# A change to a kernel

A Trainium2 kernel in raw Bass. Each change is traced through the code before it is run; then its result is given, and at the end why.

## The inputs

From the reference program:

~~~python
D_MODEL = 1024
BATCH = 1
SEQ = 512
DEPTH = 2
MIX_WIDTH = D_MODEL
MLA_WIDTH = D_MODEL // 2
SGU_WIDTH = D_MODEL // 4
POOL_WIDTH = D_MODEL // 4
MLA_HEADS = 4
V_HEAD = MLA_WIDTH // MLA_HEADS
QK_NOPE = 64
QK_ROPE = 32
QK_HEAD = QK_NOPE + QK_ROPE
Q_LORA = D_MODEL // 4
KV_LORA = D_MODEL // 8
ROPE_THETA = 10000.0
Q_BLOCK = 128
SGU_HEADS = 4
SGU_HEAD_DIM = SGU_WIDTH // SGU_HEADS
CHUNK = 128
POOL_WINDOWS = (2, 4, 8, 16)
POOL_GROUPS = len(POOL_WINDOWS)
POOL_GROUP_DIM = POOL_WIDTH // POOL_GROUPS
IN_WIDTH = Q_LORA + KV_LORA + QK_ROPE + 2 * SGU_WIDTH + POOL_WIDTH
FFN_HIDDEN = -(-8 * D_MODEL // (3 * 256)) * 256
EPS = 1e-6
N_MIXERS = 3
PLE_DIM = 256
D_FF = 4 * D_MODEL
RMS_EPS = 1e-6
SC_WIDTH = 3
ATTN_HEAD_DIM = 128
ATTN_HEADS_PER_GROUP = D_MODEL // ATTN_HEAD_DIM
DILATED_PATTERNS = ((128, 1), (512, 4), (2048, 16))
N_ATTN_GROUPS = len(DILATED_PATTERNS)
ROPE_THETA_2 = 500000.0
ROPE_DIM = ATTN_HEAD_DIM // 4
D_RNN = 1280
N_LRU_BLOCKS = 10
def setup_inputs(seed=0):
    out = dict(first_inputs(seed))
    for name, value in second_inputs(seed + 1).items():
        if name != "x":
            out[name + "_2"] = value
    return out
def setup_inputs(seed=0):
    import zlib
    import numpy as np
    out = dict(_drawn_inputs(seed))
    spreads = {}
    factors = {'g_mix_norm': 3.517,
     'g_q_lat': 8.0,
     'g_kv_lat': 4.245,
     'g_q_head': 7.304,
     'g_k_head': 7.752,
     'g_sgu_v': 46.781,
     'b_spatial': 34.461,
     'g_out_mla': 19.668,
     'g_out_sgu': 25.855,
     'g_out_pool': 30.512,
     'g_ffn_norm': 6.238,
     'norm_ple_2': 64.0,
     'norm_mix_2': 8.0,
     'norm_mlp_2': 8.0,
     'attn_w_qkv_2': 8.0,
     'attn_w_o_2': 8.0,
     'ple_w_gate_2': 3.58}
    for name, (base, spread) in spreads.items():
        noise = np.random.default_rng([zlib.crc32(name.encode()), seed]).standard_normal(out[name].shape)
        drawn = base * np.exp(spread * noise) if base else spread * noise
        out[name] = __import__('jax').numpy.asarray(drawn.astype(out[name].dtype))
    for name, factor in factors.items():
        out[name] = (out[name] * factor).astype(out[name].dtype)
    return out
~~~

## The kernel

This version passes the check below. Parts that the changes do not touch are left out, as marked.

~~~python
import math
from contextlib import ExitStack, contextmanager
import numpy as np
import concourse.bass as bass
from concourse import mybir
F32 = mybir.dt.float32
F32R = mybir.dt.float32r
BF16 = mybir.dt.bfloat16
I32 = mybir.dt.int32
ACT = mybir.ActivationFunctionType
ALU = mybir.AluOpType
P = 128
# ... lines 13 to 15 left out
Q_LORA, KV_LORA, ROPE = 256, 128, 32
NOPE, QK_HEAD, V_HEAD, HEADS = 64, 96, 128, 4
# ... lines 18 to 27 left out
TOK = T // P
LOW_PIECES = 4
HALF = T // 2
LAST_TILES = [(m, slice(0, T), m) for m in range(6)] + \
    [(m, slice(h * HALF, (h + 1) * HALF), (6 if h == 0 else 0) + m - 6) for h in range(2) for m in (6, 7)]
# ... lines 33 to 37 left out
COLUMN_AT = {name: sum(n for _, n in COLUMNS[:i]) for i, (name, _) in enumerate(COLUMNS)}
N_COLUMNS = sum(n for _, n in COLUMNS)
# ... lines 40 to 90 left out
def two_pi_parts():
    parts, rest = [], 2 * math.pi
    for _ in range(3):
# ... lines 94 to 114 left out
def build(nc, a):
    ctx = ExitStack()
    with ctx:
# ... lines 118 to 134 left out
        ones = sb("ones", [P, P])
# ... lines 136 to 209 left out
        ps = ctx.enter_context(nc.psum_tensor("psum", [P, 8, T], F32))
# ... lines 211 to 219 left out
        piece_landed = [[sem(f"piece_landed{n}_{q}") for q in range(LOW_PIECES)] for n in range(PIECED)]
# ... lines 221 to 223 left out
        x_gained = sem("x_gained")
        ones_set = sem("ones_set")
# ... lines 226 to 299 left out
        def gcol(c, rows=P):
            return cols[0:rows, c:c + 1]
# ... lines 302 to 340 left out
        def _(sp):
            def piece(n, q):
                part = slice(q * SLAB // LOW_PIECES, (q + 1) * SLAB // LOW_PIECES)
# ... lines 344 to 368 left out
            for h in range(2):
                part = slice(h * HALF, (h + 1) * HALF)
# ... lines 371 to 375 left out
        def _(pool):
            pool.memset(ones[:], 1.0).then_inc(ones_set, 1)
# ... lines 378 to 385 left out
            def split_pieces(n):
                s = n % 2
                for q in range(LOW_PIECES):
                    part = slice(q * SLAB // LOW_PIECES, (q + 1) * SLAB // LOW_PIECES)
# ... lines 390 to 397 left out
            def split(s, landed, n):
                pool.wait_ge(stage_landed[s], landed)
                pool.nop(nofuse=True)
                for q in range(LOW_PIECES):
                    part = slice(q * SLAB // LOW_PIECES, (q + 1) * SLAB // LOW_PIECES)
# ... lines 403 to 405 left out
                for q in range(LOW_PIECES):
                    part = slice(q * SLAB // LOW_PIECES, (q + 1) * SLAB // LOW_PIECES)
# ... lines 408 to 443 left out
            def pieces(n, highs, lows):
                s = n % 2
                for q in highs:
                    part = slice(q * SLAB // LOW_PIECES, (q + 1) * SLAB // LOW_PIECES)
# ... lines 448 to 454 left out
                for q in lows:
                    part = slice(q * SLAB // LOW_PIECES, (q + 1) * SLAB // LOW_PIECES)
# ... lines 457 to 500 left out
        def _(pe):
# ... lines 502 to 512 left out
            def take(p, b):
                at_least(pe, drained[b], p.drain[b] + used[b])
                used[b] += 1
# ... lines 516 to 518 left out
            def rms_sum(p):
                take(p, 7)
# ... lines 521 to 523 left out
                pe.matmul(ps[:, 7, :], ones[:], W[:, ACC, :], start=True, stop=True).then_inc(summed, 1)
            def token_sum(p, b, tiles):
                take(p, b)
# ... lines 527 to 529 left out
                for c in range(TOK):
                    last = pe.matmul(ps[:, b, c:c + 1], W[:, ACC, c * P:(c + 1) * P], ones[:, 0:1], start=True, stop=True)
                last.then_inc(summed, 1)
            def spread_norm(p, b):
                take(p, b)
# ... lines 535 to 545 left out
            def first_slab(p, banks):
# ... lines 547 to 549 left out
                for m in range(2):
                    take(p, banks[m])
# ... lines 552 to 561 left out
            def second_slab(p, banks):
                for b in banks:
                    take(p, b)
# ... lines 565 to 573 left out
            def plain_slab(p, j, banks, rh=x_high, rl=x_low_part):
                pe.wait_ge(slab_split, p.slab + j + 1)
                slab_two_tiles((p.slab + j) % 2, banks, lambda b: take(p, b), rh, rl)
            def down(p, j0, slabs, hh, hl, hid0):
                def body(slot, split_at, hid_at, at, first, last):
                    pe.wait_ge(slab_split, split_at)
                    pe.wait_ge(hidden_low, hid_at)
                    for m in range(8):
                        if first:
                            take(p, m)
# ... lines 584 to 617 left out
            def out_projection(p, rh, rl, part_ready):
                j0 = KINDS[p.kind]["slabs"] - 4
                pe.wait_ge(slab_split, p.slab + j0 + 1)
                for ks in (range(0, 6), range(6, 8)):
                    for m in range(2):
                        if ks[0] == 0:
                            take(p, m)
# ... lines 625 to 639 left out
            def conv(p):
# ... lines 641 to 645 left out
                for j in range(6):
                    s = s0 + j
                    pe.wait_ge(slab_split, s + 1)
                    slab_two_tiles(s % 2, (2 * (j % 3), 2 * (j % 3) + 1), lambda b: take(p, b), x_high, x_low_part)
                out_projection(p, tiles(hh2), tiles(hl2), lambda k: pe.wait_ge(hidden_low, p.hidden + k + 1))
            def half_sum(h, squares):
                pe.wait_ge(squares_added, sums[0] + squares)
                for c in range(2):
                    at = h * HALF + c * P
                    last = pe.matmul(ps[:, 2 + h, c:c + 1], W[:, ACC, at:at + P], ones[:, 0:1], start=True, stop=True)
# ... lines 656 to 661 left out
            def last_gates(p):
                s = (p.slab + 4) % 2
                for n, (m, part, b) in enumerate(LAST_TILES[6:]):
                    take(p, b)
                    for k in range(8):
                        if (n, k) == (3, 5):
                            take(p, 2)
                            half_sum(0, 8)
                        last = triple(ps[:, b, part], *blk(s, 2 * k + m - 6), xh[:, k, part], xl[:, k, part], k == 0, k == 7)
                    last.then_inc(last_tile_done, 1)
                half_turn(0)
            def ple(p):
                pe.wait_ge(slab_split, p.slab + 1)
                pe.wait_ge(split_low, split_base_ple(p) + 2)
                s = p.slab % 2
                for m in range(8):
                    take(p, m)
                    for kk in range(2):
                        last = triple(ps[:, m, :], *blk(s, 8 * kk + m), ph[:, kk, :], pl[:, kk, :], kk == 0, kk == 1)
                    last.then_inc(tile_done if m < 7 else slab_done, 1)
                for j in range(4):
                    pe.wait_ge(slab_split, p.slab + 2 + j)
                    if j == 0:
                        take(p, 0)
                        take(p, 1)
                        for k in range(8):
                            pe.wait_ge(x_low, 8 * p.norm + k + 1)
                            for m in range(2):
                                last = triple(ps[:, m, :], *blk((p.slab + 1) % 2, 2 * k + m), xh[:, k, :], xl[:, k, :],
                                              k == 0, k == 7)
                                if k == 7:
                                    last.then_inc(tile_done if m == 0 else slab_done, 1)
                        rms_sum(p)
                        continue
                    if j == 3 and p.layer == 1:
                        last_gates(p)
                        continue
                    for m in range(2):
                        take(p, 2 * j + m)
                        for k in range(8):
                            last = triple(ps[:, 2 * j + m, :], *blk((p.slab + 1 + j) % 2, 2 * k + m), xh[:, k, :], xl[:, k, :],
                                          k == 0, k == 7)
                        last.then_inc(tile_done if m == 0 else slab_done, 1)
            def turn_rstd(p, b):
                take(p, b)
                pe.wait_ge(rstd_ready, p.sums + 1)
                for c in range(TOK):
                    last = pe.transpose(ps[:, b, c * P:(c + 1) * P], rstd[:, c * P:(c + 1) * P], ident[:])
                last.then_inc(rstd_turned, 1)
            narrow = [0]
            def turn_rstd_twice(p, b):
                take(p, b)
                pe.wait_ge(rstd_ready, p.sums + 1)
                for n in range(2 * TOK):
                    src = by_class(rstd[0:64, :])[:, n] if n < TOK else rstd[0:64, (n - TOK) * P:(n - TOK + 1) * P]
                    last = pe.transpose(ps[:, b, n * 64:(n + 1) * 64], src, ident[0:64, 0:64])
                last.then_inc(rstd_turned, 1)
            def narrow_sum(rows, at):
                n = narrow[0]
                pe.wait_ge(narrow_squares, n + 1)
                for c in range(TOK):
                    last = pe.matmul(ps[:, 6, at + c:at + c + 1], W[rows, n % 2, c * P:(c + 1) * P], ones[rows, 0:1],
                                     start=True, stop=True)
                last.then_inc(narrow_summed, 1)
                narrow[0] += 1
            def paired_sum(j):
                n = narrow[0]
                pe.wait_ge(narrow_squares, n + 1)
                sums_of = ps[:, 6, 16 + 2 * TOK * j:16 + 2 * TOK * (j + 1)].rearrange("p (e c) -> p c e", c=TOK)
                for c in range(TOK):
                    last = pe.matmul(sums_of[:, c], W[:, n % 2, c * P:(c + 1) * P], halves[:, 0:2], start=True, stop=True)
                last.then_inc(narrow_summed, 1)
                narrow[0] += 1
            def mix(p):
                L = p.layer
                s0 = p.slab
                first_slab(p, (0, 1))
                if L:
                    plain_slab(p, 1, (2, 3))
                else:
                    second_slab(p, (2, 3))
                    pe.wait_ge(ident_landed, 16)
                turn_rstd(p, 6)
                s = (s0 + 2) % 2
                pe.wait_ge(slab_split, s0 + 3)
                for c in range(TOK):
                    if c % 2 == 0:
# ... lines 749 to 762 stand in the diff
                for h in range(HEADS):
                    take(p, h % 2)
                    for kk in range(2):
                        last = triple(ps[:, h % 2, :], *blk(s, 2 * h + kk), lath[:, kk, :], latl[:, kk, :], kk == 0, kk == 1)
                    last.then_inc(tile_done, 1)
                    if h == 1:
                        take(p, 6)
                    if h >= 1:
                        narrow_sum(slice(0, QK_HEAD), TOK * (h - 1))
                for j in range(HEADS // 2):
                    take(p, 2 + j)
                    triple(ps[:, 2 + j, :], *blk(s, 8 + j), lath[:, 2, :], latl[:, 2, :], True, True).then_inc(tile_done, 1)
                    if j == 0:
                        narrow_sum(slice(0, QK_HEAD), TOK * 3)
                for c in range(TOK):
                    take(p, 4 + c % 2)
                    triple(ps[:, 4 + c % 2, :], lath[:, 2, c * P:(c + 1) * P], latl[:, 2, c * P:(c + 1) * P],
                           wh[:, s, 12 * P:16 * P], wl[:, s, 12 * P:16 * P], True, True) \
                        .then_inc(tile_done if c < 3 else slab_done, 1)
                    if c in (0, 2):
                        paired_sum(c // 2)
                def input_steps(j, steps):
                    slab = s0 + 4 if j >= 2 else s0 + 5
                    for k in steps:
                        if k == 0:
                            if j % 2 == 0:
                                pe.wait_ge(slab_split, slab + 1)
                            take(p, j)
                        last = triple(ps[:, j, :], *blk(slab % 2, 2 * k + j % 2), xh[:, k, :], xl[:, k, :], k == 0, k == 7)
                        if k == 7:
                            last.then_inc(tile_done if j % 2 == 0 else slab_done, 1)
                def spread(h):
                    b = 7 - h % 2
                    pe.wait_ge(factors_ready, L * HEADS + h + 1)
                    take(p, b)
                    for c in range(TOK):
                        last = pe.matmul(ps[0:QK_HEAD, b, c * P:(c + 1) * P], pt1[:, h, c * QK_HEAD:(c + 1) * QK_HEAD], ident[:],
                                         start=True, stop=True)
                    last.then_inc(factors_spread, 1)
                input_steps(2, range(8))
                input_steps(3, range(8))
                for h in range(HEADS):
                    spread(h)
                def gate_products():
                    pe.wait_ge(sgu_norm, L + 1)
                    for f in range(2):
                        take(p, 2 + f)
                        for c in range(TOK):
                            for e in range(2):
                                last = pe.matmul(ps[64 * e:64 * e + 64, 2 + f, c * P:(c + 1) * P],
                                                 vs[:, c, (2 * f + e) * 64:(2 * f + e) * 64 + 64], spat[:, 2 * f + e, :],
                                                 start=True, stop=True)
                        last.then_inc(z_done, 1)
                def pool_products():
                    for f in range(2):
                        take(p, 2 + f)
                        pe.wait_ge(pool_ready, 2 * L + f + 1)
                        for e in range(2):
                            last = pe.matmul(ps[64 * e:64 * e + 64, 2 + f, :], wpool[64 * e:64 * e + 64, f, :],
                                             pin[64 * e:64 * e + 64, f, 16:], start=True, stop=True)
                        last.then_inc(z_done, 1)
                between = {5: pool_products, 7: gate_products, 11: lambda: token_sum(p, 2, 2), 13: lambda: spread_norm(p, 2),
                           14: lambda: token_sum(p, 3, 2)}
                u_pairs = {0: (0, 0), 1: (0, 2), 2: (0, 4), 3: (0, 6), 4: (1, 0), 5: (1, 2), 6: (1, 4), 8: (1, 6)}
                def values(h):
                    r = TOK * h + TOK - 1
                    pe.wait_ge(drained[6 + r % 2], turned_count(p, r))
                    take(p, h % 2)
                    for kb in range(TOK):
                        last = pe.matmul(ps[:, h % 2, kb * P:], vt1[:, kb, h * V_HEAD:(h + 1) * V_HEAD],
                                         pt1[:, kb, kb * P:], start=kb == 0, stop=kb == TOK - 1)
                    last.then_inc(values_done, 1)
                steps = HEADS * TOK
                for t in range(steps + 2):
                    if t < steps:
                        h, i = divmod(t, TOK)
                        b = 4 + t % 2
                        if i == 0:
                            pe.wait_ge(head_ready, L * HEADS + h + 1)
                            fed = 7 - h % 2
                            pe.wait_ge(drained[fed], p.drain[fed] + (2 if fed == 7 else 4) + h // 2)
                        take(p, b)
# ... lines 845 to 853 left out
                    if t >= 2:
# ... lines 855 to 858 left out
                        take(p, b)
# ... lines 860 to 862 left out
                def out_part(m, parts):
                    if parts[0] == 6:
                        if m % 2 == 0:
                            pe.wait_ge(slab_split, s0 + 7 + m // 2)
                        take(p, m)
# ... lines 868 to 948 left out
            def attn(p):
# ... lines 950 to 971 left out
                for batch in range(2):
# ... lines 973 to 988 left out
                    for g in range(GROUPS):
                        for half in range(2):
# ... lines 991 to 998 left out
                            for c in range(TOK):
                                if (g, half, c) == (2, 1, 3):
                                    scores(H0 + 1, 0)
                                    exchange(H0)
                                if half == 0:
                                    take(p, 4 + c)
                                    if batch and g == 0:
                                        if c < 2:
                                            pe.wait_ge(pair_copied[c + 2], H0)
                                        else:
                                            pe.wait_ge(o_copied, H0 - 3 + c)
                                for k in range(4):
                                    kk = 4 * half + k
                                    if g == 0:
                                        la, lb = ah[:, kk, c * P:(c + 1) * P], al[:, kk, c * P:(c + 1) * P]
                                    else:
                                        la, lb = by_class(ah[:, kk, :])[:, c], by_class(al[:, kk, :])[:, c]
                                    last = triple(ps[:, 4 + c, :], la, lb, wh[:, s % 2, k * 512:(k + 1) * 512],
                                                  wl[:, s % 2, k * 512:(k + 1) * 512], kk == 0, kk == 7)
                                if half == 1 and c < 3:
                                    last.then_inc(tile_done, 1)
                            last.then_inc(slab_done, 1)
                    for j in range(BATCH_HEADS):
                        H = H0 + j
                        if j < BATCH_HEADS - 1:
                            if j:
                                scores(H + 1, 0)
                                exchange(H)
                            scores(H + 1, 1)
                            if j:
                                values_pair(H - 1, 2)
                                values_pair(H - 1, 3)
                            scores(H + 1, 2)
                            if j == 0:
                                for b in (4, 5):
                                    pe.wait_ge(drained[b], p.drain[b] + used[b])
                            turn_pair(H, 0)
                            scores(H + 1, 3)
                            turn_pair(H, 1)
                            if j == 0:
                                for b in (6, 7):
                                    pe.wait_ge(drained[b], p.drain[b] + used[b])
                            values_pair(H, 0)
                            turn_pair(H, 2)
                            values_pair(H, 1)
                            turn_pair(H, 3)
                        else:
                            values_pair(H - 1, 2)
                            values_pair(H - 1, 3)
                            exchange(H)
                    H = H0 + BATCH_HEADS - 1
                    slab = s0 + j0 + 18
                    pe.wait_ge(slab_split, slab + 1)
                    pe.wait_ge(tile_masked, TILES * (H + 1))
                    take(p, 0)
                    take(p, 1)
                    if batch == 0:
                        half_slab(slab, 0, attn_high, attn_low, range(8))
                        last_values(H)
                        half_slab(slab, 1, attn_high, attn_low, range(8))
                        pe.wait_ge(stats_used, H + 1)
                    else:
                        rh, rl = tiles(o2h), tiles(o2l)
                        half_slab(slab, 0, rh, rl, range(4), head_split)
                        half_slab(slab, 1, rh, rl, range(4))
                        last_values(H)
                        half_slab(slab, 0, rh, rl, range(4, 7), head_split)
                        half_slab(slab, 1, rh, rl, range(4, 7))
                        half_slab(slab, 0, rh, rl, (7,), head_split)
                        half_slab(slab, 1, rh, rl, (7,))
                        pe.wait_ge(stats_used, H + 1)
                        plain_slab(p, j0 + 19, (2, 3), rh, rl)
                        for b in (0, 1):
                            pe.wait_ge(pair_copied[b + 2], H + 1)
                        plain_slab(p, j0 + 20, (4, 5), rh, rl)
                        pe.wait_ge(o_copied, H + 1)
                        plain_slab(p, j0 + 21, (6, 7), rh, rl)
            def final(p):
                take(p, 3)
                half_sum(1, 10)
# ... lines 1079 to 1084 stand in the diff
                programs[p.kind](p)
        @block.scalar
        def _(act):
            step = Chain(act, act_step)
            state = dict(sq=0, sums=0, landed=0)
            reader = [None, None]
            def load(dst, src):
                act.dma_start(dst, src).then_inc(phase_landed, 16)
                state["landed"] += 16
            def square(src, rows=P, p=None, m=None):
                n = state["sq"]
                if reader[n % 2]:
                    act.wait_ge(*reader[n % 2])
                dst = W[0:rows, SQ[n % 2], :]
                if p is not None:
                    dst, src = operand(p, dst, m)
                act.activation(dst, src, ACT.Square).then_inc(squares_ready, 1)
                state["sq"] += 1
                return n
            added = [0]
            def square_tiles(sources):
                for src in sources:
                    n = square(src)
                    added[0] += 1
                    reader[n % 2] = (squares_added, added[0])
            def root(b, n, rows=P):
                state["sums"] += 1
                act.wait_ge(summed, state["sums"])
                at_least(act, rstd_ready, state["sums"] - 1)
                act.activation(W[0:rows, ROOT, :], ps[0:rows, b, :], ACT.Sqrt, scale=1.0 / n,
                               bias=gcol(COLUMN_AT["eps"], rows)).then_inc(drained[b], 1)
            def norm_square(p, m):
                n = square(None, p=p, m=m)
                added[0] += 1
                reader[n % 2] = (squares_added, added[0])
            def open_first(p):
                for m in range(DT):
                    act.wait_ge(*x_ready(p, None, m))
                    if m % 2:
                        at_least(act, x_low, m - 3)
                        act.activation(ps[:, 6 + m // 2 % 2, :], x[:, m, :], ACT.Copy, scale=gcol(p.gain + m)).then_inc(x_gained, 1)
                    act.activation(xh[:, m, :], x[:, m, :], ACT.Copy, scale=gcol(p.gain + m)).then_inc(x_scaled, 1)
                for m in range(DT):
                    at_least(act, squares_added, m - 1)
                    act.activation(ps[:, 4 + m % 2, :], x[:, m, :], ACT.Square).then_inc(squares_ready, 1)
                    state["sq"] += 1
                    added[0] += 1
                    reader[m % 2] = (squares_added, added[0])
            def open_norm(p, before, first_square):
                for m in range(DT):
                    act.wait_ge(*x_ready(p, before, m))
                    act.activation(xh[:, m, :], x[:, m, :], ACT.Copy, scale=gcol(p.gain + m)).then_inc(x_scaled, 1)
                    if m >= first_square:
                        norm_square(p, m)
            def keep_sum(p, before, m):
                act.wait_ge(*x_ready(p, before, m))
                src, order = summed_tile(p, before, m)
                act.activation(x[:, m, :], ps[:, m, :], ACT.Copy)
                act.activation(order(high_of(p, m)), src, ACT.Copy, scale=gcol(p.gain + m)).then_inc(x_scaled, 1)
            def square_sum(p, m):
                act.wait_ge(x_low, 8 * p.norm + m + 1)
                act.activation(ps[:, m, :], ps[:, m, :], ACT.Square).then_inc(squares_ready, 1)
                n = state["sq"]
                state["sq"] += 1
                added[0] += 1
                reader[n % 2] = (squares_added, added[0])
            def open_psum_norm(p, before):
                for m in range(DT + 1):
                    if m < DT:
                        keep_sum(p, before, m)
                    if m >= 1:
                        square_sum(p, m - 1)
            def split_tile(dst, src, scale=1.0):
                act.activation(dst, src, ACT.Copy, scale=scale).then_inc(split_high, 1)
            def ffn(p):
                def pair(i, f0):
                    for m in range(2):
                        act.wait_ge(drained[m], i + (p.drain[m] + 1))
                        act.activation(W[:, 4 + m, :], W[:, m, :], ACT.Silu).then_inc(act_fn, 1)
                    for m in range(2):
# ... lines 1165 to 1195 left out
            def last_gates(p):
                for n, (m, part, b) in enumerate(LAST_TILES):
# ... lines 1198 to 1229 left out
            def narrow_square(src, rows):
                n = nsq[0]
                at_least(act, narrow_summed, n - 1)
                act.activation(W[rows, n % 2, :], src, ACT.Square).then_inc(narrow_squares, 1)
# ... lines 1234 to 1237 left out
            def mix(p):
# ... lines 1239 to 1241 left out
                every, rot = slice(0, P), slice(64, 96)
# ... lines 1243 to 1266 left out
                rows = slice(0, QK_HEAD)
                for h in range(HEADS):
                    act.wait_ge(tile_done, t0 + h + 1)
                    narrow_square(ps[rows, h % 2, :], rows)
                    gain = COLUMN_AT["q_head"] + L
                    act.activation(qk1[rows, 2 * h, :], ps[rows, h % 2, :], ACT.Copy, scale=cols[rows, gain:gain + 1]) \
                        .then_inc(drained[h % 2], 1)
                for j in range(HEADS // 2):
# ... lines 1275 to 1277 left out
                    for e in range(2):
                        half = slice(NOPE * e, NOPE * (e + 1))
# ... lines 1280 to 1335 left out
            def split_after(p, n, dsts, srcs):
                for k, (dst, src) in enumerate(zip(dsts, srcs)):
# ... lines 1338 to 1395 left out
            act.activation(stat[:, 0:1], ones[:, 0:1], ACT.Square)
# ... lines 1397 to 1422 left out
        def _(dve):
# ... lines 1424 to 1577 left out
            def last_gates(p, following, run, fn0):
# ... lines 1579 to 1584 left out
                def results(h, tiles):
                    part = slice(h * HALF, (h + 1) * HALF)
# ... lines 1587 to 1602 left out
                for n, (m, part, b) in enumerate(LAST_TILES):
# ... lines 1604 to 1648 left out
            def rotate(tile, r0, signal):
                rows = slice(r0, r0 + ROPE)
                step(dve.stream_shuffle(W[rows, RSH, :], tile[rows, :], [(i + 16) % 32 for i in range(32)]))
                step(tt(W[rows, RSH, :], W[rows, RSH, :], rope[rows, 1, :], ALU.mult))
                step(tt(tile[rows, :], tile[rows, :], rope[rows, 0, :], ALU.mult))
                tt(tile[rows, :], W[rows, RSH, :], tile[rows, :], ALU.add).then_inc(signal, 1)
# ... lines 1655 to 1659 left out
            def apply(tile, gain, rs, n_signal=scaled):
                rows = tile.shape[0]
                return dve.scalar_tensor_tensor(out=tile, in0=tile, scalar=cols[0:rows, gain:gain + 1], in1=rs,
                                                op0=ALU.mult, op1=ALU.mult)
            def mix(p):
# ... lines 1665 to 1789 left out
                def scale_out(b, tiles, gain):
                    dve.wait_ge(norm_spread, 3 * L + b - 1)
                    for n, tile in enumerate(tiles):
# ... lines 1793 to 1797 left out
                def low_out(first, k0, tiles):
                    for n, tile in enumerate(tiles):
# ... lines 1800 to 1845 left out
            def attn(p):
                d = p.drain
                rows = slice(0, ROPE)
                scratch = [(W[rows, 6, :], W[rows, 7, :]), (probs[rows, 0, 0:T], probs[rows, 0, T:2 * T])]
# ... lines 1850 to 1858 left out
                def evict(part, n, b, scr, drained_at):
                    straight, crossed = scr
                    tile, rotated = qk2[:, 12 * part + n, :], qk2[rows, 12 * part + n, :]
# ... lines 1862 to 1868 left out
                    scaled_by(straight, ps[rows, b, :], rope[rows, 0, :])
                    dve.stream_shuffle(crossed, ps[rows, b, :], turned)
                    scaled_by(kept(tile), came(ps[:, b, :]), came(rstd[:])).then_inc(drained[b], 1)
                    dve.wait_ge(drained[b], drained_at)
                    step(scaled_by(crossed, crossed, rope[rows, 1, :]))
# ... lines 1874 to 1915 left out
                for e in range(2):
                    step(tt(rope[rows, e, :], rope[rows, e, :], rstd[rows, :], ALU.mult))
# ... lines 1918 to 2001 left out
def weight_stream(i):
# ... lines 2003 to 2022 left out
    def mlp(l):
        s = []
        for half in range(2):
            c = slice(half * 2048, (half + 1) * 2048)
# ... lines 2027 to 2045 left out
def columns(i):
# ... lines 2047 to 2066 left out
    return np.concatenate([parts[name] for name, _ in COLUMNS], 1)
# ... lines 2068 to 2074 left out
    eye, nothing = np.eye(32, dtype=np.float32), np.zeros((P, 32), np.float32)
# ... lines 2076 to 2103 left out
~~~

## The check

Each version is built for the chip and then run in the instruction-level simulator with its race detector on. The run must end, and the outputs must be finite and agree with the reference within bounds. A version can fail by a data race, a semaphore race, a deadlock, NaN or inf, wrong values, a read of memory that it has not written, or a refusal by the build. The simulator fills memory that was never written with NaN and refuses most reads of bytes that still belong to an earlier tile.

## Change 1, to the kernel above

~~~diff
--- before.py
+++ after.py
@@ -749,14 +749,16 @@
                         take(p, 4 + c // 2)
                     out = ps[:, 4 + c // 2, (c % 2) * 256:(c % 2) * 256 + 256]
                     for k in range(8):
+                        if c == 1 and k % 3 == 0:
+                            if k == 0:
+                                take(p, 6)
+                            narrow_sum(slice(0, P), TOK * (k // 3))
                         ha, la = xh[:, k, c * P:(c + 1) * P], xl[:, k, c * P:(c + 1) * P]
                         hb, lb = wh[:, s, k * 256:(k + 1) * 256], wl[:, s, k * 256:(k + 1) * 256]
                         last = triple(out, ha, la, hb, lb, k == 0, k == 7)
                     last.then_inc(tile_done if c < 3 else slab_done, 1)
-                    if c == 0:
-                        take(p, 6)
-                        for n, rows in enumerate([slice(0, P), slice(0, P), slice(0, P), slice(64, 96)]):
-                            narrow_sum(rows, TOK * n)
+                    if c == 1:
+                        narrow_sum(slice(64, 96), TOK * 3)
                 s = (s0 + 3) % 2
                 pe.wait_ge(slab_split, s0 + 4)
                 pe.wait_ge(split_low, split_base_mix(p) + 3)
@@ -1079,6 +1081,8 @@
                 half_turn(1)
             pe.wait_ge(ones_set, 1)
             pe.wait_ge(halves_set, 4)
+            for _ in range(18):
+                pe.matmul(ps[:, 0, 0:P], ones[:], ones[:], start=True, stop=True)
             programs = dict(mix=mix, ffn=ffn, conv=conv, mlp=mlp, ple=ple, attn=attn, final=final)
             for p in PHASES:
                 start_phase(p)
~~~

### Trace

1. Hunk one is inside `mix(p)` on PE, in the `for c in range(TOK)` loop. It removes the block after `c == 0` that did `take(p, 6)` and four `narrow_sum` calls. It puts `take(p, 6)` before `c == 1, k == 0`, three sums at `k` = 0, 3, 6, and the fourth, with `slice(64, 96)`, after the `c == 1` group. It touches bank 6, W slots 0 and 1, `narrow_squares`, `narrow_summed` and `drained[6]`. Hunk two adds 18 matmuls of `ones` by `ones` into `ps[:, 0, 0:P]` before `start_phase`.

2. Indices. TOK = 512/128 = 4. With `k % 3 == 0` over 0..7 the trips are k = 0, 3, 6, so `k // 3` is 0, 1, 2 and the columns start at 0, 4, 8. The fourth call starts at 12. The old list had full rows at 0, 4, 8 and `slice(64, 96)` at 12. `narrow[0]` still steps once per call, so W slots are 0, 1, 0, 1 and the waits are `narrow_squares` >= n+1 for the same n. All four pairs of rows and columns match.

3. Does a sum in the middle of an open group destroy it? At c = 1 `out` is bank 4, columns 256:512, and `triple` starts it at k = 0 and stops it at k = 7. Each sum uses `start=True` on bank 6. The Trainium skill on PSUM says a first matmul clears bits only in the 2 KiB bank of its output. Bank 4's bits survive, so k = 3 and k = 6 still accumulate. The c = 0 half of bank 4 is already complete when the c = 1 start clears the bits, as before. In bank 6 every matmul of these sums is complete by itself, so clearing there loses nothing.

4. Does the order of takes change? `take(p, 4)` falls at c = 0, `take(p, 6)` before c = 1, `take(p, 5)` at c = 2. That is the old sequence. `used[6]` is 1 from `turn_rstd(p, 6)` and becomes 2 here, and the wait still precedes the first sum. Bank 6 is not overwritten before its transposed rstd is drained.

5. Can the moved waits form a cycle? Formerly PE needed all four `narrow_squares` before it issued c = 1. So the ACT squares could depend on nothing later than the c = 0 `tile_done`. Now PE needs the first square at the same point and the other three at later points. ACT's `at_least(act, narrow_summed, n - 1)` asks for one sum before square 2 and two sums before square 3; PE gives them at k = 0 and k = 3. Square 2 is needed at k = 6 and square 3 after k = 7. Between these points PE waits on nothing new, so the chain advances.

6. Is any order lost? The second `tile_done` of the slab now precedes the fourth sum, while before it followed it. A reader that took only `tile_done` as proof of the fourth sum would be exposed. The sums carry `narrow_summed` as their own signal. The consumer's lines for these four sums are left out, so no such reader is visible. W slot reuse by `narrow_square` is guarded by `narrow_summed`, not by `tile_done`. The c = 2 and c = 3 signals keep their order after all four sums.

7. The warm-up matmuls. `ones` is [128, 128], already the stationary operand in `rms_sum`; as moving operand it gives 128 columns, 512 bytes of bank 0. Pool's memset increments `ones_set`, and PE waits for 1 just above the loop. The operands are written and the output is legal PSUM.

8. Does another engine touch bank 0 then? ACT's `open_first` writes banks `6 + m // 2 % 2` and `4 + m % 2`, that is 4 to 7. The table-load activation writes `stat`. DVE's opening lines are left out, but `x_gained` data lies in banks 6 and 7. The next printed users of bank 0 are PE's own slab matmuls and, after their signals, the drains.

9. Are the leftovers harmful? Each warm-up writes 128.0 with `start=True`. Matmuls complete in program order by the skill's TensorE page, so the repeated writes and the following slab are ordered on that engine. The slab's k = 0 product starts a new group and clears the bits of bank 0, so the value 128 is not added. No `used` or semaphore count moves.

10. Weighing. No certain fault appears. The riskiest change is the fourth sum now issued after the second `tile_done`; its own `narrow_summed` increment carries that order, with only the unseen consumer lines left as doubt. The starts inside the open group close by the bank separation. The forecast is that the version runs and agrees with the reference.

Verdict before the run: it passes the check (chance of passing: 88 in 100).

### Result

The version passed the check. It also gave the right result on a Trainium2 chip.

## Why change 1 passed

A near version failed with a data race:

~~~text
PsumBankConflict: PSUM bank conflict (core 0): Activation WRITE(psum) and the earlier PE WRITE(psum) both use PSUM bank 6, partitions 0-31, and nothing orders them: the earlier instruction is PE instruction #17 and engine Activation is only synchronized with PE instructions through #0.
Prior Instruction I-668 :  PE Matmult out=[dt.float32@psum_set+3072:[[4096, 128], [1, 128]]] in=[dt.float32@ones_set:[[128, 128], [1, 128]], dt.float32@ones_set:[[128, 128], [1, 128]]] start_tensor_calc=True stop_tensor_calc=True tile_size=(128, 128) tile_position=(0, 0) 
[cut]
~~~

From that version to this one:

~~~diff
--- before.py
+++ after.py
@@ -1083,5 +1083,5 @@
             pe.wait_ge(halves_set, 4)
             for _ in range(18):
-                pe.matmul(ps[:, 6, 0:P], ones[:], ones[:], start=True, stop=True)
+                pe.matmul(ps[:, 0, 0:P], ones[:], ones[:], start=True, stop=True)
             programs = dict(mix=mix, ffn=ffn, conv=conv, mlp=mlp, ple=ple, attn=attn, final=final)
             for p in PHASES:
~~~

The easiest place to break is the bank that the 18 added matmuls write. They stand before `start_phase`, after only `ones_set` and `halves_set`, and they carry no `then_inc`, so only a later PE signal can order another engine after them. ACT's `open_first` writes `ps[:, 6 + m // 2 % 2, :]` and `ps[:, 4 + m % 2, :]`, that is banks 4 to 7, and its printed lines show no wait on a PE signal. The near version wrote `ps[:, 6, 0:P]`, and its message names an Activation write against PE instruction #17 in bank 6, which is one of the 18 added matmuls, since both its operands are `ones`. The Activation line is not printed in the message; the `x_gained` write in `open_first` is the likely one. The passing version writes `ps[:, 0, 0:P]`. Bank 0 is outside 4 to 7, and its next printed use is PE's own `first_slab(p, (0, 1))` or another first phase, whose readers follow PE's signals. The rule is the PSUM page's: two engines must not use one bank and quadrant unordered.

The moved sums hold because each is made of complete matmuls in bank 6 while the open group is in bank 4, so their starts clear no bit of that group. Each still waits on `narrow_squares`, and `take(p, 6)` still precedes the first.

The trace in hindsight. Step 8 decided it: "that is 4 to 7" recounts correctly, since 6 + m // 2 % 2 gives 6 or 7 and 4 + m % 2 gives 4 or 5. Steps 6 and 8 rested partly on left-out lines, the consumer of the four sums and DVE's opening; the run settles both for the simulator, and the correct chip result shows no harm in that run. Step 10 ranked the fourth sum as riskiest, while the near run shows the warm-up bank was a real risk, which step 8 had already closed. Step 5's chain recounts: square 2 needs one sum, square 3 needs two, supplied at k = 0 and k = 3.

To carry over. When unsignalled warm-up matmuls are added ahead of a kernel's first phase, list every PSUM bank that the other engines read or write before their first wait on PE, and check that the scratch bank is not among them.
